# Stick-breaking attention: score banks regrouped from one per head to one per key block, with matching changes in scores, softplus, suffix sums and values

A Trainium2 kernel in Tile, reviewed for correctness before it was run.

## The reference

~~~python
import jax, jax.numpy as jnp
from jax import lax
import numpy as np
D_MODEL = 1024
BATCH = 1
SEQ = 256
DEPTH = 2
N_MIXERS = 2
SB_HEADS = 16
SB_HEAD_DIM = D_MODEL // SB_HEADS
Q_BLOCK = 128
D_RNN = (D_MODEL * 5) // 4
LRU_BLOCKS = 10
LRU_BLOCK_W = D_RNN // LRU_BLOCKS
CONV_W = 4
LRU_C = 8.0
D_FF = ((8 * D_MODEL // 3 + 127) // 128) * 128
N_SUB = 3
MACARON_W = 0.5
EPS = 1e-6
N_SB_LAYERS = (DEPTH + 1) // 2
N_LRU_LAYERS = DEPTH // 2
kernel_name = "hybrid_stickbreak_rglru_macaron_adaln"
def rmsnorm(x, g):
    xf = x.astype(jnp.float32)
    inv = lax.rsqrt(jnp.mean(xf * xf, axis=-1, keepdims=True) + EPS)
    return (xf * inv).astype(x.dtype) * g
def sublayer_input(x, g, mod_j):
    shift, scale, gate = mod_j[:, 0], mod_j[:, 1], mod_j[:, 2]
    h = rmsnorm(x, g) * (1 + scale[:, None, :]) + shift[:, None, :]
    return h, (1 + gate)[:, None, :]
def swiglu(h, w_gu, w_down):
    g, u = jnp.split(h @ w_gu, 2, axis=-1)
    return (jax.nn.silu(g) * u) @ w_down
def stick_breaking_attention(h, w_qkv, w_o):
    B, S, _ = h.shape
    qkv = (h @ w_qkv).reshape(B, S, 3, SB_HEADS, SB_HEAD_DIM)
    qkv = jnp.transpose(qkv, (2, 0, 3, 1, 4)).astype(jnp.float32)
    q = qkv[0] * (SB_HEAD_DIM ** -0.5)
    k, v = qkv[1], qkv[2]
    outs = []
    for blk in range(S // Q_BLOCK):
        t0 = blk * Q_BLOCK
        L = t0 + Q_BLOCK
        z = jnp.einsum('bhqd,bhkd->bhqk', q[:, :, t0:L], k[:, :, :L])
        t_idx = t0 + jnp.arange(Q_BLOCK)
        s_idx = jnp.arange(L)
        mask = s_idx[None, :] < t_idx[:, None]
        log_keep = jnp.where(mask, jax.nn.log_sigmoid(-z), 0.0)
        later = lax.cumsum(log_keep, axis=3, reverse=True) - log_keep
        w = jnp.where(mask, jnp.exp(jax.nn.log_sigmoid(z) + later), 0.0)
        outs.append(jnp.einsum('bhqk,bhkd->bhqd', w, v[:, :, :L]))
    o = jnp.concatenate(outs, axis=2)
    o = jnp.transpose(o, (0, 2, 1, 3)).reshape(B, S, D_MODEL).astype(h.dtype)
    return o @ w_o
def _lin_rec_combine(left, right):
    a1, b1 = left
    a2, b2 = right
    return a1 * a2, a2 * b1 + b2
def rglru_block(h, w_in, conv_w, conv_b, w_r, b_r, w_i, b_i, lam, w_out):
    B, S, _ = h.shape
    gate, xb = jnp.split(h @ w_in, 2, axis=-1)
    xp = jnp.pad(xb, ((0, 0), (CONV_W - 1, 0), (0, 0)))
    xc = conv_b + xp[:, 0:S] * conv_w[0]
    for tap in range(1, CONV_W):
        xc = xc + xp[:, tap:tap + S] * conv_w[tap]
    xblk = xc.reshape(B, S, LRU_BLOCKS, LRU_BLOCK_W)
    r = jax.nn.sigmoid(jnp.einsum('bsnk,nkj->bsnj', xblk, w_r).reshape(B, S, D_RNN) + b_r)
    i = jax.nn.sigmoid(jnp.einsum('bsnk,nkj->bsnj', xblk, w_i).reshape(B, S, D_RNN) + b_i)
    log_a = -LRU_C * r.astype(jnp.float32) * jax.nn.softplus(-lam.astype(jnp.float32))
    a = jnp.exp(log_a)
    b = jnp.sqrt(-jnp.expm1(2.0 * log_a)) * (i * xc).astype(jnp.float32)
    _, hs = lax.associative_scan(_lin_rec_combine, (a, b), axis=1)
    y = jax.nn.gelu(gate) * hs.astype(h.dtype)
    return y @ w_out
def setup_inputs(seed: int = 0) -> dict:
    key = jax.random.key(seed)
    ks = jax.random.split(key, 24)
    D = D_MODEL
    f32 = jnp.float32
    nrm = lambda k, shape, s: jax.random.normal(k, shape, f32) * s
    x = nrm(ks[0], (BATCH, SEQ, D), 1.0)
    c = nrm(ks[1], (BATCH, D), 1.0)
    mod_w = nrm(ks[2], (DEPTH, D, N_SUB * 3 * D), 0.2 * D ** -0.5)
    mod_b = nrm(ks[3], (DEPTH, N_SUB * 3 * D), 0.05)
    norm_g = 1.0 + nrm(ks[4], (DEPTH, N_SUB, D), 0.02)
    ffn_w_gu = nrm(ks[5], (DEPTH, 2, D, 2 * D_FF), D ** -0.5)
    ffn_w_down = nrm(ks[6], (DEPTH, 2, D_FF, D), D_FF ** -0.5)
    sb_w_qkv = nrm(ks[7], (N_SB_LAYERS, D, 3 * D), D ** -0.5)
    sb_w_o = nrm(ks[8], (N_SB_LAYERS, D, D), D ** -0.5)
    lru_w_in = nrm(ks[9], (N_LRU_LAYERS, D, 2 * D_RNN), D ** -0.5)
    lru_conv_w = nrm(ks[10], (N_LRU_LAYERS, CONV_W, D_RNN), CONV_W ** -0.5)
    lru_conv_b = nrm(ks[11], (N_LRU_LAYERS, D_RNN), 0.02)
    lru_w_r = nrm(ks[12], (N_LRU_LAYERS, LRU_BLOCKS, LRU_BLOCK_W, LRU_BLOCK_W), LRU_BLOCK_W ** -0.5)
    lru_b_r = nrm(ks[13], (N_LRU_LAYERS, D_RNN), 0.1)
    lru_w_i = nrm(ks[14], (N_LRU_LAYERS, LRU_BLOCKS, LRU_BLOCK_W, LRU_BLOCK_W), LRU_BLOCK_W ** -0.5)
    lru_b_i = nrm(ks[15], (N_LRU_LAYERS, D_RNN), 0.1)
    a_c = jax.random.uniform(ks[16], (N_LRU_LAYERS, D_RNN), f32, 0.9, 0.999)
    a0 = a_c ** (1.0 / LRU_C)
    lru_lambda = jnp.log(a0) - jnp.log1p(-a0)
    lru_w_out = nrm(ks[17], (N_LRU_LAYERS, D_RNN, D), D_RNN ** -0.5)
    final_norm_g = 1.0 + nrm(ks[18], (D,), 0.02)
    return {"x": x, "c": c, "mod_w": mod_w, "mod_b": mod_b, "norm_g": norm_g,
            "ffn_w_gu": ffn_w_gu, "ffn_w_down": ffn_w_down,
            "sb_w_qkv": sb_w_qkv, "sb_w_o": sb_w_o,
            "lru_w_in": lru_w_in, "lru_conv_w": lru_conv_w, "lru_conv_b": lru_conv_b,
            "lru_w_r": lru_w_r, "lru_b_r": lru_b_r, "lru_w_i": lru_w_i, "lru_b_i": lru_b_i,
            "lru_lambda": lru_lambda, "lru_w_out": lru_w_out, "final_norm_g": final_norm_g}
def reference(x, c, mod_w, mod_b, norm_g, ffn_w_gu, ffn_w_down, sb_w_qkv, sb_w_o,
              lru_w_in, lru_conv_w, lru_conv_b, lru_w_r, lru_b_r, lru_w_i, lru_b_i,
              lru_lambda, lru_w_out, final_norm_g):
    B = x.shape[0]
    c_act = jax.nn.silu(c)
    for layer in range(DEPTH):
        mod = (c_act @ mod_w[layer] + mod_b[layer]).reshape(B, N_SUB, 3, D_MODEL)
        h, g = sublayer_input(x, norm_g[layer, 0], mod[:, 0])
        x = x + MACARON_W * g * swiglu(h, ffn_w_gu[layer, 0], ffn_w_down[layer, 0])
        h, g = sublayer_input(x, norm_g[layer, 1], mod[:, 1])
        j = layer // N_MIXERS
        if layer % N_MIXERS == 0:
            y = stick_breaking_attention(h, sb_w_qkv[j], sb_w_o[j])
        else:
            y = rglru_block(h, lru_w_in[j], lru_conv_w[j], lru_conv_b[j], lru_w_r[j], lru_b_r[j],
                            lru_w_i[j], lru_b_i[j], lru_lambda[j], lru_w_out[j])
        x = x + g * y
        h, g = sublayer_input(x, norm_g[layer, 2], mod[:, 2])
        x = x + MACARON_W * g * swiglu(h, ffn_w_gu[layer, 1], ffn_w_down[layer, 1])
    return rmsnorm(x, final_norm_g)
_drawn_inputs = setup_inputs
def setup_inputs(seed=0):
    import zlib
    import numpy as np
    out = dict(_drawn_inputs(seed))
    spreads = {}
    factors = {'lru_b_r': 8.0, 'lru_b_i': 3.405, 'final_norm_g': 2.909}
    for name, (base, spread) in spreads.items():
        noise = np.random.default_rng([zlib.crc32(name.encode()), seed]).standard_normal(out[name].shape)
        drawn = base * np.exp(spread * noise) if base else spread * noise
        out[name] = __import__('jax').numpy.asarray(drawn.astype(out[name].dtype))
    for name, factor in factors.items():
        out[name] = (out[name] * factor).astype(out[name].dtype)
    return out
~~~

## The kernel before

This version passed the check below.

Parts that the change does not touch are left out, as marked.

~~~python
from contextlib import ExitStack
import concourse.bass as bass
import concourse.tile as tile
from concourse import mybir
from concourse._compat import with_exitstack
F32 = mybir.dt.float32
F32R = mybir.dt.float32r
BF16 = mybir.dt.bfloat16
AF = mybir.ActivationFunctionType
ALU = mybir.AluOpType
PSUM = bass.MemoryType.PSUM
P = 128
T = 256
TX = T + 2
D = 1024
KD = D // P
DFF = 2816
NF = DFF // P
DR = 1280
NR = DR // P
NB = NR // 2
S = 384
EPS = 1e-6
NEG = -1e30
LRU_C = 8.0
MAC = 0.5
CH = 2048
HALF = 1024
SQ = 8
NFIRST = 2
LAT0, RATE0, RATE = 1250.0, 390.0, 360.0
LAT1 = 2050.0
LASTY = 900.0
SMALL = (0,1,3,7)
EARLY, MID, LATE = 4, 3, 9
AHEAD = {(1, 0): 3}
KICK0, COPIED, PLAIN = (1, 4), (7,), 2
HXPAD, HKPAD, ARPAD = 112, 16, 56
SKIP = 1
OFF_NG = 0
OFF_MB = OFF_NG + 6 * KD
OFF_FG = OFF_MB + 2 * 9 * KD
OFF_CW = OFF_FG + KD
OFF_CB = OFF_CW + 4 * NR
OFF_BR = OFF_CB + NR
OFF_BI = OFF_BR + NR
OFF_LAM = OFF_BI + NR
NPAR = OFF_LAM + NR
NP0 = OFF_MB + 3 * KD
TABLES = {
# ... lines 51 to 57 left out
TABLE_NS = 1283.0
CELL = P
LOOK, MARGIN = 6, 500.0
# ... lines 61 to 79 left out
class Buf:
    def __init__(self, space=None, n=1, ap=None, name=""):
        self.space, self.n, self.fixed, self.name = space, n, ap, name
        self.at, self.uses, self.hist, self.all, self.users = None, 0, {}, [], []
# ... lines 84 to 94 left out
LAT = {"PE": 230.0, "ACT": 210.0, "DVE": 170.0, "DMA": 3500.0, "POOL": 200.0}
START = {"PE": 1170.0, "DVE": 2840.0, "ACT": 1960.0, "DMA": 2900.0}
SAME = {"PE": 0.0, "ACT": 140.0, "DVE": 60.0, "DMA": 0.0, "POOL": 100.0}
class Program:
    def __init__(self):
        self.ops, self.loads = [], {}
        self.pe = 0.0
    def op(self, eng, cost, fn, r=(), w=(), after=(), table=None, lat=None):
        o = Op()
        o.eng, o.cost, o.fn, o.table, o.lat = eng, cost, fn, table, lat
# ... lines 105 to 153 left out
    def schedule(self):
# ... lines 155 to 325 left out
        return sorted(order, key=lambda o: o.start)
def c_act(n, psum=False, ptr=0):
    return (51.0 if psum else 93.0) + 0.8333 * n + 93.0 * ptr
def c_dve(n):
    return 68.0 + 1.042 * n
def c_mm(n, passes=3):
    return (432.0 if passes == 4 else 114.0 * passes) * max(n, 256) / 256
def c_dma(n, rate=RATE):
    return n * P * 4 / rate + 20.0
@with_exitstack
def trunk(ctx, tc, xT, cb, par, modw, gu0, gu, wdn, qk, wv, wo, win, wri, wout, out):
# ... lines 337 to 340 left out
    const = ctx.enter_context(tc.tile_pool(name="const", bufs=1))
    psum = ctx.enter_context(tc.tile_pool(name="ps", bufs=1, space=PSUM))
    def f32(ap):
        return ap.bitcast(F32)
    def ring(name, n, cols, dt=F32, pl=const, pitch=0):
        if pitch:
            whole = pl.tile([P, n * pitch], dt, tag=name, name=name)
            tiles = [whole[:, i * pitch : i * pitch + cols] for i in range(n)]
        else:
            tiles = [pl.tile([P, cols], dt, tag=f"{name}{i}", name=f"{name}{i}") for i in range(n)]
# ... lines 351 to 363 left out
    const.tile([P, HXPAD], F32, tag="pad0", name="pad0")
    hxr, _ = ring("hx", 20, TX, F32R, pitch=320)
    const.tile([P, HKPAD], F32, tag="pad2", name="pad2")
# ... lines 367 to 392 left out
    def enter(k):
# ... lines 394 to 399 left out
        pl = st.enter_context(tc.tile_pool(name=f"ph{k}", bufs=1, reuse_waits="tile"))
        tiles = []
        for n, c, dt in zip("rf", phases[k]["size"], phases[k]["dts"]):
            tiles.append(pl.tile([P, c * CELL], dt, name=f"arena{n}{k}") if c else None)
        phase.update(tiles=tiles, stack=st, now=k)
    def fixed(name, cols, dt=F32):
        return const.tile([P, cols], dt, tag=name, name=name)
# ... lines 407 to 450 left out
    def act_dma(dst, src, r, w, lat=2600.0):
        return pr.op("ACT", 60.0, lambda: act.dma_start(dst(), src), r, w, lat=lat)
    def A(o, i, f, n, r, w, table=None, psum=False, ptr=0, after=(), **kw):
        def fn():
            act.activation(o(), i(), f, **{k: (v() if callable(v) else v) for k, v in kw.items()})
# ... lines 456 to 483 left out
    class Acc:
        def __init__(self, name):
            self.b = Buf(banks, name=name)
            self.started = False
        def group(self, part, o, w, wc, xs, xc, stop, parts=(None,), passes=(0, 1, 2)):
            b = self.b
            start = not self.started
# ... lines 491 to 505 left out
    xs_n = [T]
    def group32(acc, part, o, w, wc, x32, xc, n, stop):
        b = acc.b
        start = not acc.started
        acc.started = True
        pr.op("PE", c_mm(n, 4), lambda: pe.matmul(o(b()), wc(w()), xc(x32()), start=start, stop=stop, skip_group_check=True),
              [w, x32] + ([] if start else [(b, "start")]), [(b, part)] + ([(b, "start")] if start else []))
    def group(acc, part, o, w, wc, xs, xc, n, stop, parts=(None,)):
        xs_n[0] = n
        return acc.group(part, o, w, wc, xs, xc, stop, parts)
# ... lines 516 to 542 left out
    def add_square(gen, d):
# ... lines 544 to 552 left out
        else:
            V(lambda: dve.tensor_tensor(a(), a(), q(), ALU.add), T, [q, a], [a])
    def rstd(gen):
        qs = ssq.pop(gen)
        b = Buf(banks)
        sign = 1.0
        if not isinstance(qs, tuple):
# ... lines 560 to 562 left out
            def fn():
                for i in range(2):
                    pe.matmul(b()[:, :T], none_, y[i](), start=i == 0, stop=i == 1)
            pr.op("PE", c_mm(T, 2), fn, list(y), [b])
            qs = ()
        for i, q in enumerate(qs):
            q, c, h, o = (q[0], q[2], q[1], q[2]) if isinstance(q, tuple) and len(q) == 3 else \
                (*(q if isinstance(q, tuple) else (q, slice(0, T))), None, slice(0, T))
            pr.op("PE", c_mm(T, 4), lambda i=i, q=q, c=c, o=o: pe.matmul(
                b()[:, o], ones, q()[:, c], start=i == 0, stop=i == len(qs) - 1, skip_group_check=True),
                [(q, h)] + [b] * (i > 0), [b])
        r = Buf(rmsr)
        o = Buf(rstr)
        A(r, lambda: b()[:, :T], AF.Ln, T, [b], [r], table="lnexp", psum=True, ptr=1, bias=eps_t, scale=sign / D)
        A(o, r, AF.Exp, T, [r], [o], table="lnexp", scale=-0.5)
        return o
    def scaled(gen, d):
        gs, sh = mfin[gen + (1,)], mfin[gen + (0,)]
        hi, lo = Buf(hxr), Buf(hxr)
        gcur.setdefault(gen, []).append((hi, lo))
        c = slice(d, d + 1)
        shc = lambda: sh()[:, c].to_broadcast([P, 2])
        A(lambda: hi()[:, T:], shc, AF.Copy, 2, [(sh, d)], [(hi, 1)])
        V(lambda: dve.tensor_tensor(lo()[:, T:], shc(), f32(hi()[:, T:]), ALU.subtract), 2, [(sh, d), (hi, 1)], [(lo, 1)])
        A(lambda: hi()[:, :T], x[d], AF.Copy, T, [x[d], (gs, d)], [(hi, 0)], ptr=1, scale=lambda: gs()[:, c])
        V(lambda: dve.scalar_tensor_tensor(lo()[:, :T], x[d](), gs()[:, c], f32(hi()[:, :T]), ALU.mult, ALU.subtract), T,
          [x[d], (gs, d), (hi, 0)], [(lo, 0)], ptr=1)
    def norm_chunk(gen, d, q, whole=False):
        gs, sh = mfin[gen + (1,)], mfin[gen + (0,)]
        hp, hi, lo = Buf(hpr), Buf(hxr), Buf(hxr)
        hcur.setdefault(gen, []).append((hi, lo))
        c = slice(d, d + 1)
        V(lambda: dve.scalar_tensor_tensor(hp(), x[d](), gs()[:, c], q(), ALU.mult, ALU.mult), T, [x[d], (gs, d), q], [hp], ptr=1)
        h = None
        if whole:
            h = Buf(hpr)
            A(h, hp, AF.Identity, T, [hp, (sh, d)], [h], ptr=1, bias=lambda: sh()[:, c])
        A(lambda: hi()[:, :T], hp, AF.Identity, T, [hp, (sh, d)], [hi], ptr=1, bias=lambda: sh()[:, c])
        V(lambda: dve.scalar_tensor_tensor(lo()[:, :T], hp(), sh()[:, c], f32(hi()[:, :T]), ALU.add, ALU.subtract), T,
          [hp, (sh, d), hi], [lo], ptr=1)
        return h
# ... lines 604 to 614 left out
    def down(l, s, nxt, srcs, ys, nlast, hook=None, post=None, n32=0, kicks=(0,)):
        accs = [Acc(f"acc_{l}_{s}_{i}") for i in range(5)]
        place = [(accs[d // 2], d % 2) for d in range(7)] + [(accs[4], 0)]
        gate = mfin[l, s, 2]
        n = len(srcs)
        ws = []
        def step(d, k):
# ... lines 622 to 624 left out
            if k < 2 * n32:
                c0 = (k % 2) * D + d * P
                group32(acc, j, o, ws[k], lambda u: u[:, c0 : c0 + P], y, lambda v: v[:, yc], T, False)
            else:
                group(acc, j, o, ws[k], lambda u: u[:, d * P : (d + 1) * P], y, lambda v: v[:, yc], T, k == 2 * n - 1)
        def residual(d):
            acc, j = place[d]
            m = 2 if nxt == "end" and d == KD - 1 else 1
            for h in range(m):
                w, v = slice(h * T // m, (h + 1) * T // m), h if m > 1 else None
                def fn(w=w):
                    dve.scalar_tensor_tensor(x[d]()[:, w], acc.b()[:, j * T + w.start : j * T + w.stop], gate()[:, d : d + 1],
                                             x[d]()[:, w], ALU.mult, ALU.add)
                V(fn, T // m, [(acc.b, j), (gate, d), (x[d], v)], [(x[d], v)], ptr=1)
            if m > 1:
                q = Buf(sqr)
                for h in range(m):
                    w = slice(h * T // m, (h + 1) * T // m)
                    A(lambda w=w: q()[:, w], lambda w=w: x[d]()[:, w], AF.Square, T // m, [(x[d], h)], [(q, h)])
                    ssq[nxt] += ((q, h, w),)
# ... lines 645 to 650 left out
        for c in range(n):
# ... lines 652 to 655 left out
            else:
                ws += load(srcs[c], CH, f"dn_{l}_{s}_{c}")
            if hook is not None and c < n - nlast - SKIP:
                hook(c)
            if c < n - nlast:
                for d in range(KD):
                    for k in (2 * c, 2 * c + 1):
                        step(d, k)
                        if d == 0 and k == 2 * c and c in kicks:
                            kick_op(*place[d])
            if post is not None:
                post(c)
        for ds in ((0, 1), (2, 3), (4, 5), (6,), (7,)):
# ... lines 669 to 671 left out
            for d in ds:
                residual(d)
    def up(acc, ws, gen, kick=False):
        for k in range(KD):
            for g in range(2):
                c0 = (k % 4) * 256 + g * P
                h = hkick[gen] if kick and k == 0 and gen in hkick else hcur[gen][k]
                group(acc, (g, 0), lambda b, g=g: b[:, g * T : (g + 1) * T], ws[k // 4],
                      lambda u, c0=c0: u[:, c0 : c0 + P], h, lambda v: v[:, :T], T, k == KD - 1)
    def kick_op(acc, j, key=None):
        b = acc.b
        pr.op("PE", 130.0, lambda: pe.matmul(b()[:, j * T : j * T + 64], zero[:, :P], ident[:, :64], start=False, stop=False,
                                             skip_group_check=True), [(b, "start")], [(b, j if key is None else key)])
    def up_first(gen, ws, scale=(1.0, 1.0)):
        gx = gcur.pop(gen)
        accs = {}
        for i, w in enumerate(ws):
            accs[i] = [Acc(f"first_{gen}_{i}_{g}") for g in range(2)]
            for k in range(KD):
# ... lines 691 to 701 left out
        norm(gen, q)
        for i in range(len(ws)):
            yield [evict(i, g) for g in range(2)]
    def swiglu_tile(acc, y):
        b = acc.b
        sg, a = Buf(sgr), Buf(ar)
        A(sg, lambda: b()[:, :T], AF.Silu, T, [(b, (0, 0))], [sg], table="silu", psum=True)
        V(lambda: dve.tensor_tensor(a(), b()[:, T:], sg(), ALU.mult), T, [(b, (1, 0)), sg], [a])
        split(y, a, T)
# ... lines 711 to 713 left out
    def ffn(l, s, nxt, hook):
        j = 2 * l + (s == 2)
        if j == 0:
            rows, F = new_phase(88, 30, (F32, F32))
        else:
            R, _ = new_phase(2 * NF * 2 + AHEAD.get((l, s), 0) * 9, 0)
# ... lines 720 to 724 left out
        if j == 0:
# ... lines 726 to 730 left out
            def early(k, w):
                if k == KD:
                    return
                last[:] = [mod_tile(0, 0, w, k, last, LAT0 if k < 3 + w else LAT1, RATE0, Buf(rows, 8), [gbias] if k == w == 0 else [])]
                m, f = mraw[0, 0, w], mfin[0, 0, w]
                mk, fk = (lambda: m()[:, k : k + 1]), (lambda: f()[:, k : k + 1])
# ... lines 737 to 739 left out
                else:
                    A(fk, mk, AF.Identity, 1, [(m, k), (pars, 0)], [(f, k)], ptr=1, bias=lambda: col(boff + k))
            def plain_group(acc, g, raw, part, c0):
                b, start = acc.b, g == 0
                acc.started = True
                pr.op("PE", c_mm(T, 4), lambda: pe.matmul(b()[:, g * T : (g + 1) * T], raw()[:, c0 : c0 + P], h0(),
                                                          start=start, stop=False, skip_group_check=True),
                      [(raw, part), h0] + ([] if start else [(b, "start")]),
                      [(b, (g, 0))] + ([(b, "start")] if start else []))
            xq, xq_parts = Buf(F, 14, name="xq"), (range(1, 2), range(2, 4), range(4, KD))
            def normed(ks, after=()):
                d0, n = ks[0], len(ks)
                pr.op("DVE", c_dve(n * T), lambda: dve.tensor_tensor(
                    (xq()[:, (d0 - 1) * T : (d0 - 1 + n) * T]).rearrange("p (d t) -> p d t", d=n),
                    xall[:, d0 * T : (d0 + n) * T].rearrange("p (d t) -> p d t", d=n),
                    q().unsqueeze(1).to_broadcast([P, n, T]), ALU.mult), [x[d] for d in ks] + [q], [(xq, d0)], after)
            def first_chunk(k):
                part = [ks[0] for ks in xq_parts if k in ks][0]
                gs, sh = mfin[0, 0, 1], mfin[0, 0, 0]
                hp, hi, lo = Buf(hpr), Buf(hxr), Buf(hxr)
                hcur.setdefault((0, 0), []).append((hi, lo))
                xk = lambda: (xq()[:, (k - 1) * T : k * T])
                for o in (lambda: hi()[:, :T], hp):
                    copied = A(o, xk, AF.Identity, T, [(xq, part), (gs, k), (sh, k)], [hp if o is hp else hi], ptr=2,
                      scale=lambda: gs()[:, k : k + 1], bias=lambda: sh()[:, k : k + 1])
                V(lambda: dve.tensor_tensor(lo()[:, :T], hp(), f32(hi()[:, :T]), ALU.subtract), T, [hp, hi], [lo])
# ... lines 766 to 768 left out
            for k in range(KD):
# ... lines 770 to 790 left out
                for f in range(SQ):
                    h = other if other and f == 2 else hcur[0, 0][k]
                    for g in range(2):
                        i, c0 = divmod((f * 2 + g) * P, size)
# ... lines 795 to 797 left out
                        group(accs[f], (g, 0), lambda b, g=g: b[:, g * T : (g + 1) * T], ws[i],
                              lambda u, c0=c0: u[:, c0 : c0 + P], h, lambda v: v[:, :T], T, k == KD - 1)
                        if k in KICK0 and f == g == 0:
                            kick_op(accs[f], 0, (0, 0))
            chained(lambda: pars()[:, NP0:], par, NPAR - NP0, [(pars, 1)])
            R, _ = new_phase(2 * NF * 2, 0)
# ... lines 804 to 806 left out
        else:
            f0 = NFIRST
            def first_out(g, gr, gc, u, ur, uc):
                sg, a = Buf(sgr), Buf(ar)
                A(sg, g, AF.Silu, T, [g, gr], [sg], table="silu", ptr=1, bias=gc)
                V(lambda: dve.scalar_tensor_tensor(a(), u(), uc(), sg(), ALU.add, ALU.mult), T, [u, ur, sg], [a], ptr=1)
                split(tile_out(), a, T)
            for (g, gr, gc), (u, ur, uc) in up_first((l, s), [load(gu[j, f], CH, f"gu_{j}_{f}") for f in range(f0)]):
                first_out(g, gr, gc, u, ur, uc)
        for f in range(f0, NF):
            hook(f)
            acc = Acc(f"g_{j}_{f}")
            up(acc, load(gu[j, f], CH, f"gu_{j}_{f}", chained if j == 0 and f == f0 else None), (l, s), f == (f0 + 1 if j == 0 else f0))
            swiglu_tile(acc, tile_out())
        down(l, s, nxt, [wdn[j, :, 2 * c : 2 * c + 2, :].rearrange("p k d -> p (k d)") for c in range(NF // 2)],
             lambda k: (ys[k], slice(0, T)), 2, lambda c: hook(NF + 2 * c), kicks=())
    def attention(l, s, nxt, hook):
        R, F = new_phase(88, 24)
        A(lam, lambda: col(OFF_LAM, NR), AF.Abs, NR, [pars], [lam], after=[pr.last_pe])
        A(lam, lam, AF.Exp, NR, [lam], [lam], table="lnexp", scale=-1.0)
        A(lam, lam, AF.Ln, NR, [lam], [lam], table="lnexp", bias=1.0)
        V(lambda: dve.tensor_scalar(nlam(), col(OFF_LAM, NR), -1.0, 0.0, ALU.mult, ALU.max), NR, [pars], [nlam])
        V(lambda: dve.tensor_tensor(lam(), lam(), nlam(), ALU.add), NR, [lam, nlam], [lam])
        V(lambda: dve.tensor_scalar(nsp(), lam(), -LRU_C, None, ALU.mult), NR, [lam], [nsp])
        V(lambda: dve.tensor_scalar(psp(), lam(), LRU_C, None, ALU.mult), NR, [lam], [psp])
        vs, qs, zs, ws_, os_, firsts = {}, {}, {}, {}, {}, []
        def v_load(fp):
            vs[fp] = (Acc(f"v{fp}"), load(wv[fp], CH, f"v{fp}", kind=Moving))
        def v_mm(fp):
            acc, w = vs[fp]
            b = acc.b
            for k in range(KD):
                for tb in range(2):
                    c0 = (k % 4) * 256
                    hh, hl = hcur[l, s][k]
                    wh, wl = w[k // 4]
                    start = not acc.started
                    acc.started = True
                    def fn(start=start, k=k, tb=tb, hh=hh, hl=hl, wh=wh, wl=wl, c0=c0, b=b):
                        o = b()[:, tb * T : (tb + 1) * T]
                        for n, (u, v) in enumerate(((hh, wh), (hh, wl), (hl, wh))):
                            pe.matmul(o, u()[:, tb * P : (tb + 1) * P], v()[:, c0 : c0 + 256], start=start and n == 0,
                                      stop=k == KD - 1 and n == 2, skip_group_check=True)
                    pr.op("PE", c_mm(T), fn, [wh, wl, hh, hl] + ([] if start else [(b, "start")]),
                          [(b, tb)] + ([(b, "start")] if start else []))
                    if fp and k == tb == 0:
                        kick_op(acc, 0, 0)
        def v_out(fp):
            acc, _ = vs[fp]
            b = acc.b
            y = Buf(R, 4, name=f"vh{fp}"), Buf(R, 4, name=f"vl{fp}")
            rd = [(b, 0), (b, 1)]
            A(y[0], b, AF.Copy, 512, rd, [y[0]], psum=True)
            V(lambda: dve.tensor_tensor(y[1](), b(), f32(y[0]()), ALU.subtract), 512, rd + [y[0]], [y[1]])
            vs[fp] = y
        def q_load(f):
            return load(qk[f], CH, f"qk{f}")
        def q_proj(f):
            if f == 0:
                firsts.append(up_first((l, s), [q_load(i) for i in range(NFIRST)], (0.125, 1.0)))
            y = qs[f] = Buf(R, 4, name=f"qh{f}"), Buf(R, 4, name=f"ql{f}")
            if f < NFIRST:
                def put(g, t, rd, c):
                    cols = slice(g * T, (g + 1) * T)
                    A(lambda: y[0]()[:, cols], t, AF.Identity, T, [t, rd], [(y[0], g)], ptr=1, bias=c)
                    V(lambda: dve.scalar_tensor_tensor(y[1]()[:, cols], t(), c(), f32(y[0]()[:, cols]), ALU.add,
                                                       ALU.subtract), T, [t, rd, (y[0], g)], [(y[1], g)])
                for g, v in enumerate(next(firsts[0])):
                    put(g, *v)
                return
            acc = Acc(f"qk{f}")
            up(acc, q_load(f), (l, s), True)
            def put2(g, scale):
                b, rd = acc.b, (acc.b, (g, 0))
                cols = slice(g * T, (g + 1) * T)
                A(lambda: y[0]()[:, cols], lambda: b()[:, cols], AF.Copy, T, [rd], [(y[0], g)], psum=True, scale=scale)
                V(lambda: dve.scalar_tensor_tensor(y[1]()[:, cols], b()[:, cols], scale, f32(y[0]()[:, cols]), ALU.mult,
                                                   ALU.subtract), T, [rd, (y[0], g)], [(y[1], g)])
            for g in range(2):
                put2(g, (0.125, 1.0)[g])
        W2 = 2 * S
        BL = (slice(0, T), slice(T, S))
        def blk(ap, i):
            return ap.rearrange("p (e s) -> p e s", e=2)[:, :, BL[i]]
        def hd(ap, e):
            return ap[:, e * S : (e + 1) * S]
        def scores(fs):
            ops = []
            for f in fs:
                qh, ql = qs.pop(f)
                zs[f] = Buf(banks), Buf(banks)
                def masked(b):
                    def fn():
                        diag = b().rearrange("p (e t) -> p e t", e=2)[:, :, :P]
                        pe.matmul(diag, ident, mask.rearrange("p (e t) -> p e t", e=2), start=True, stop=False,
                                  skip_group_check=True)
                    pr.op("PE", c_mm(T, 1), fn, [], [b])
                def products(zb=zs[f], qh=qh, ql=ql):
                    for i, (kc, qc) in enumerate(((slice(T, T + P), slice(0, T)), (slice(T + P, 2 * T), slice(P, T)))):
                        for n, (v, w) in enumerate(((qh, qh), (qh, ql), (ql, qh))):
                            for e in range(2):
                                rows = slice(e * 64, (e + 1) * 64)
                                pe.matmul(zb[e]()[:, BL[i]], v()[rows, kc], w()[rows, qc], start=False,
                                          stop=i == 1 and n == 2, skip_group_check=True)
                for e in range(2):
                    masked(zs[f][e])
                ops.append((products, [qh, ql], list(zs[f])))
            def whole():
                for fn, _, _ in ops:
                    fn()
            pr.op("PE", 460.0 + 510.0 * len(fs), whole, [q for _, r, _ in ops for q in r], [z for _, _, w in ops for z in w])
            for f in fs:
                softplus(f)
        def softplus(f):
            u = Buf(F, 6, name=f"u{f}")
            for e in range(2):
                A(lambda e=e: hd(u(), e), lambda b=zs[f][e]: b()[:, :S], AF.Abs, S, [zs[f][e]], [(u, e)], psum=True)
            A(u, u, AF.Exp, W2, [u], [u], table="lnexp", scale=-1.0)
            A(u, u, AF.Ln, W2, [u], [u], table="lnexp", bias=1.0)
            for e in range(2):
                V(lambda e=e, b=zs[f][e]: dve.scalar_tensor_tensor(hd(u(), e), b()[:, :S], 0.0, hd(u(), e), ALU.max, ALU.add),
                  S, [zs[f][e], (u, e)], [(u, e)])
            y = ws_[f] = Buf(R, 6, name=f"sh{f}"), Buf(R, 6, name=f"sl{f}")
            split(y, u, W2)
        def sums(f):
            sp_ = ws_.pop(f)
            w = Buf(F, 6, name=f"w{f}")
            def head(e):
                b = zs[f][e]
                def fn():
                    for j, q in enumerate(sp_):
                        pe.matmul(b()[:, :S], ntri, hd(q(), e), start=False, stop=False, skip_group_check=True)
                        pe.matmul(b()[:, P:T], none_, hd(q(), e)[:, T:], start=False, stop=j == 1, skip_group_check=True)
                pr.op("PE", c_mm(S, 2) + c_mm(P, 2), fn, list(sp_), [b])
                A(lambda: hd(w(), e), lambda: b()[:, :S], AF.Exp, S, [b], [(w, e)], table="lnexp", psum=True)
            for e in range(2):
                head(e)
            zs.pop(f)
            y = os_[f] = Buf(R, 6, name=f"wh{f}"), Buf(R, 6, name=f"wl{f}")
            split(y, w, W2)
        def values(f):
            wh, wl = os_.pop(f)
            vh, vl = vs[f // 2]
            b = Buf(banks)
            def fn():
                for tb in range(2):
                    vc = slice(tb * T + (f % 2) * P, tb * T + (f % 2 + 1) * P)
                    o = b() if tb == 0 else b().rearrange("p (e t) -> p e t", e=2)[:, :, P:]
                    for i, (u, v) in enumerate(((vh, wh), (vh, wl), (vl, wh))):
                        pe.matmul(o, u()[:, vc], blk(v(), tb), start=tb == 0 and i == 0, stop=i == 2,
                                  skip_group_check=True)
            pr.op("PE", c_mm(512) + c_mm(T), fn, [vh, vl, wh, wl], [b])
            oh, ol = os_[f] = Buf(R, 2, name=f"oh{f}"), Buf(R, 2, name=f"ol{f}")
            for e in range(2):
                rows = slice(e * 64, (e + 1) * 64)
                bi = lambda e=e, rows=rows: b()[rows, e * T : (e + 1) * T]
                A(lambda rows=rows: oh()[rows, :], bi, AF.Copy, T, [b], [(oh, e)], psum=True)
                V(lambda rows=rows, bi=bi: dve.tensor_tensor(ol()[rows, :], bi(), f32(oh()[rows, :]), ALU.subtract), T,
                  [b, (oh, e)], [(ol, e)])
        def v_proj(fp):
            v_load(fp)
            v_mm(fp)
            v_out(fp)
        def q(f):
            hook(f)
            q_proj(f)
        q(0)
        v_proj(0)
        q(1)
        scores((0, 1))
        v_proj(1)
        q(2)
        sums(0)
        q(3)
        sums(1)
        scores((2, 3))
        values(0)
        v_proj(2)
        q(4)
        sums(2)
        values(1)
        q(5)
        sums(3)
        scores((4, 5))
        q(6)
        values(2)
        sums(4)
        q(7)
        values(3)
        sums(5)
        scores((6, 7))
        v_proj(3)
        values(4)
        sums(6)
        values(5)
# ... lines 1002 to 1006 left out
        down(l, s, nxt, [wo[:, 2 * c : 2 * c + 2, :].rearrange("p k d -> p (k d)") for c in range(4)],
             lambda k: (os_[k], slice(0, T)), 2, lambda c: hook(8 + c), tail, kicks=())
    def rglru(l, s, nxt):
        N32 = 0
        KEEP, TAPACT, SQACT = 2, False, (4,)
        R, F = new_phase(8 * (NB - N32), 86 - 4 * KEEP)
        xc, rr, th, gt, sig, wg, firsts = {}, {}, {}, {}, [], {}, []
        def of(t, n):
            return t[n // 2], n % 2, slice((n % 2) * T, (n % 2 + 1) * T)
        def conv(n, evict=None, acc=None):
            if n % 2 == 0:
# ... lines 1018 to 1023 left out
            else:
                b, o = acc.b, (n % 2) * T
                src, rd, own = (lambda a, m: b()[:, o : o + m]), [(b, (n % 2, 0))], False
            if TAPACT or acc is not None:
                A(lambda: c()[:, cs], lambda: src(0, T), AF.Identity, T, rd + [pars], [(c, e)], ptr=2, psum=acc is not None,
                  scale=lambda: col(OFF_CW + 3 * NR + n), bias=lambda: col(OFF_CB + n))
            else:
                V(lambda: dve.tensor_scalar(c()[:, cs], src(0, T), col(OFF_CW + 3 * NR + n), col(OFF_CB + n), ALU.mult,
                                            ALU.add), T, rd + [pars], [(c, e)], ptr=2)
            for tap in range(3):
                back = 3 - tap
                z = 0 if own else back
                def fn(tap=tap, back=back, z=z):
                    u = c()[:, e * T + z : (e + 1) * T]
                    dve.scalar_tensor_tensor(u, src(back, T - z), col(OFF_CW + tap * NR + n), u, ALU.mult, ALU.add)
                V(fn, T, rd + [pars, (c, e)], [(c, e)], ptr=1)
        def gates(n):
# ... lines 1041 to 1050 left out
            for g in range(2):
                c0 = (n % 4) * 256 + g * P
                b, start = acc.b, g == 0
                pr.op("PE", c_mm(T, 4), lambda g=g, c0=c0, start=start: pe.matmul(
                    b()[:, g * T : (g + 1) * T], w()[:, c0 : c0 + P], c()[:, cs], start=start, stop=True,
                    skip_group_check=True), [w, (c, e)] + ([] if start else [(b, "start")]),
                    [(b, g)] + ([(b, "start")] if start else []))
            i = Buf(sgr)
            sig.append(A(lambda: r()[:, cs], lambda: b()[:, :T], AF.Sigmoid, T, [(b, 0), pars], [(r, e)], table="sig",
                         psum=True, ptr=1, bias=lambda: col(OFF_BR + n)))
            sig.append(A(i, lambda: b()[:, T:], AF.Sigmoid, T, [(b, 1), pars], [i], table="sig", psum=True, ptr=1,
                         bias=lambda: col(OFF_BI + n)))
            sig.append(A(lambda: t()[:, cs], lambda: r()[:, cs], AF.Tanh, T, [(r, e), psp], [(t, e)], table="sig", ptr=1,
                         scale=lambda: psp()[:, n : n + 1]))
            V(lambda: dve.tensor_tensor(c()[:, cs], c()[:, cs], i(), ALU.mult), T, [(c, e), i], [(c, e)])
# ... lines 1066 to 1081 left out
        def gate_proj(n2):
# ... lines 1083 to 1088 left out
            g = gt[n2] = Buf(F, 4)
            A(g, b, AF.Copy, 2 * T, [(b, (0, 0)), (b, (1, 0))], [g], psum=True)
        for n2 in range(NB):
            xb_proj(n2)
# ... lines 1093 to 1099 left out
        def decay(n2):
            r, t, q = rr[n2], th[n2], Buf(F, 4)
            for e in range(2):
                n, cs = 2 * n2 + e, slice(e * T, (e + 1) * T)
                exps.append(A(lambda cs=cs: r()[:, cs], lambda cs=cs: r()[:, cs], AF.Exp, T, [(r, e), nsp], [(r, e)],
                              table="exp", ptr=1, scale=lambda n=n: nsp()[:, n : n + 1], after=sig))
            if n2 in SQACT:
                A(q, r, AF.Square, 2 * T, [(r, 0), (r, 1)], [q])
            else:
                V(lambda: dve.tensor_tensor(q(), r(), r(), ALU.mult), 2 * T, [(r, 0), (r, 1)], [q])
            tt = [(t, 0), (t, 1)]
            V(lambda: dve.scalar_tensor_tensor(t(), q(), 1.0, t(), ALU.add, ALU.mult), 2 * T, [q] + tt, tt)
        def scan(n2):
            r, t, c = rr[n2], th[n2], xc[n2]
            tt, cc = [(t, 0), (t, 1)], [(c, 0), (c, 1)]
            sqs.append(A(t, t, AF.Sqrt, 2 * T, tt, tt, table="sqrt", after=exps))
            V(lambda: dve.tensor_tensor(c(), c(), t(), ALU.mult), 2 * T, cc + tt, cc)
            for e in range(2):
                cs = slice(e * T, (e + 1) * T)
                V(lambda cs=cs: dve.tensor_tensor_scan(t()[:, cs], r()[:, cs], c()[:, cs], 0.0, ALU.mult, ALU.add), T,
                  [(c, e), (r, e)], [(t, e)], 600.0)
        def output(n2):
            g, t = gt[n2], th[n2]
            tt = [(t, 0), (t, 1)]
            if n2 >= NB - KEEP:
                b, g = g, rr[n2]
                rg = [(g, 0), (g, 1)]
                A(g, b, AF.Gelu_apprx_tanh, 2 * T, [(b, (0, 0)), (b, (1, 0))], rg, table="gelu", psum=True, after=sqs)
            else:
                rg = [g]
                A(g, g, AF.Gelu_apprx_tanh, 2 * T, [g], [g], table="gelu", after=sqs)
            V(lambda: dve.tensor_tensor(t(), t(), g(), ALU.mult), 2 * T, tt + rg, tt)
            if n2 < N32:
# ... lines 1133 to 1138 left out
            for e in range(2):
                ys.append((y, slice(e * T, (e + 1) * T)))
        for n2 in range(NB):
            decay(n2)
# ... lines 1143 to 1166 left out
    def warm(n, after=()):
        def fn():
            for _ in range(n):
                pe.matmul(spare()[:, :T], zero[:, :P], zero, start=True, stop=True, skip_group_check=True)
        pr.op("PE", n * 109.0, fn, [], [spare], after)
    def first_loads(F):
        c, b = Buf(modr), [Buf(banks), Buf(banks)]
        act_dma(lambda: c()[:1, :], cb, [], [c], 300.0)
        def cond(h, after=()):
            cs = slice(h * 512, (h + 1) * 512)
            A(lambda: cact()[:, cs], b[h], AF.Silu, 512, [b[h]], [(cact, h)], table="silu", psum=True, after=after)
        warm(EARLY)
        for h in range(2):
            cs = slice(h * 512, (h + 1) * 512)
            pr.op("PE", 1870.0, lambda h=h, cs=cs: pe.matmul(b[h]()[:, :], ones[:1, :], c()[:1, cs], start=True, stop=True),
                  [c], [b[h]])
        cond(0)
        warm(MID, [pr.last_pe])
        pairs = []
        for h, (scalar_, vector_, extra) in enumerate(((0, 2, 0), (2, 0, NP0))):
            d = 4 * h
            a0, n = d * T, 4 * T + extra
# ... lines 1189 to 1198 left out
            p = Buf(F, 4)
            V(lambda sq=sq, p=p: dve.tensor_tensor(p(), sq()[:, : 2 * T], sq()[:, 2 * T :], ALU.add), 2 * T,
              [(sq, "V"), (sq, scalar_), (sq, scalar_ + 1)], [p])
            if h == 0:
                pairs += [(p, slice(0, T)), (p, slice(T, 2 * T))]
            else:
                one = Buf(F, 2)
                fold = V(lambda p=p: dve.tensor_tensor(one(), p()[:, :T], p()[:, T:], ALU.add), T, [p], [one])
                pairs.append((one, slice(0, T)))
        ssq[0, 0] = tuple(pairs)
        pr.op("DVE", 80.0, lambda: dve.scalar_tensor_tensor(gbias(), col(OFF_MB + KD, KD), 1.0, col(OFF_NG, KD), ALU.add,
                                                            ALU.mult), [(pars, 0)], [gbias], [fold])
    parts = [(0, 0, 2), (0, 1, 1), (0, 1, 0), (0, 1, 2), (0, 2, 1), (0, 2, 0), (0, 2, 2)]
    parts += [(1, i, w) for i in range(3) for w in (1, 0, 2)]
    todo = [(key, t) for key in parts for t in range(KD)]
    rate = {0: (1.25, SQ, 30), 1: (1.5, 0, 8), 2: (1.3, 0, 32), 3: (1.3, 0, 32)}
    due = {0: 24, 1: 48, 2: 72, 3: len(todo)}
    def hook(ph):
        r, lo, hi = rate[ph]
        done = [0.0]
        def fn(pos):
            if pos < lo:
                return
            done[0] += r * (pos - done[1] if len(done) > 1 else 1)
            done[1:] = [pos]
            while todo and (done[0] >= 1.0 or (pos >= hi and len(parts) * KD - len(todo) < due[ph])):
                done[0] -= 1.0
                key, t = todo.pop(0)
# ... lines 1227 to 1272 left out
_INS = ["xT", "cb", "par", "modw", "gu0", "gu", "wdn", "qk", "wv", "wo", "win", "wri", "wout"]
def kernel(**inputs):
# ... lines 1275 to 1277 left out
    laid = _layout({k: np.asarray(v) for k, v in inputs.items()})
    nc = bacc.Bacc("TRN2", target_bir_lowering=False, num_devices=1, dynamic_dma_scratch_size=2048)
    arrays, args = {}, []
    for name in _INS:
        a = laid[name]
        arrays[f"in_{name}"] = a
        args.append(nc.dram_tensor(f"in_{name}", a.shape, mybir.dt.from_np(a.dtype), kind="ExternalInput").ap())
    args.append(nc.dram_tensor("out_0", (P, KD, T), F32, kind="ExternalOutput").ap())
# ... lines 1286 to 1291 left out
~~~

## The change

Each head pair `f` keeps two PSUM banks for its transposed scores. They are now split by key block instead of by head: bank 0 holds both heads against keys 0–127 (512 columns), bank 1 both heads against keys 128–255 (256 columns). The suffix-sum products then run as wide matmuls over both heads, and the cross-block sum becomes one 256-column product per split half instead of two 128-column ones. As the two heads use different row halves of the PE array and now share a bank, `whole` interleaves two head pairs so that neighbouring matmuls write different banks.

~~~diff
--- before.py
+++ after.py
@@ -884,64 +884,75 @@
                                                    ALU.subtract), T, [rd, (y[0], g)], [(y[1], g)])
             for g in range(2):
                 put2(g, (0.125, 1.0)[g])
         W2 = 2 * S
-        BL = (slice(0, T), slice(T, S))
+        BL = (slice(0, 2 * T), slice(2 * T, 2 * S))
+        NC = (2 * T, T)
         def blk(ap, i):
-            return ap.rearrange("p (e s) -> p e s", e=2)[:, :, BL[i]]
-        def hd(ap, e):
-            return ap[:, e * S : (e + 1) * S]
+            return ap[:, BL[i]]
+        def first(ap):
+            return ap.rearrange("p (e t) -> p e t", e=2)[:, :, :P]
+        def second(ap):
+            return ap.rearrange("p (e t) -> p e t", e=2)[:, :, P:]
         def scores(fs):
             ops = []
             for f in fs:
                 qh, ql = qs.pop(f)
                 zs[f] = Buf(banks), Buf(banks)
-                def masked(b):
+                def masked(b, i):
                     def fn():
-                        diag = b().rearrange("p (e t) -> p e t", e=2)[:, :, :P]
-                        pe.matmul(diag, ident, mask.rearrange("p (e t) -> p e t", e=2), start=True, stop=False,
-                                  skip_group_check=True)
+                        diag, m = b()[:, :T], mask
+                        if i == 0:
+                            diag, m = first(b()), mask.rearrange("p (e t) -> p e t", e=2)
+                        pe.matmul(diag, ident, m, start=True, stop=False, skip_group_check=True)
                     pr.op("PE", c_mm(T, 1), fn, [], [b])
-                def products(zb=zs[f], qh=qh, ql=ql):
-                    for i, (kc, qc) in enumerate(((slice(T, T + P), slice(0, T)), (slice(T + P, 2 * T), slice(P, T)))):
-                        for n, (v, w) in enumerate(((qh, qh), (qh, ql), (ql, qh))):
+                for i in range(2):
+                    masked(zs[f][i], i)
+                ops.append((zs[f], qh, ql))
+            def product(pair, e, i, n):
+                zb, qh, ql = pair
+                kc, qc = ((slice(T, T + P), slice(0, T)), (slice(T + P, 2 * T), slice(P, T)))[i]
+                v, w = ((qh, qh), (qh, ql), (ql, qh))[n]
+                rows, m = slice(e * 64, (e + 1) * 64), NC[i] // 2
+                pe.matmul(zb[i]()[:, e * m : (e + 1) * m], v()[rows, kc], w()[rows, qc], start=False,
+                          stop=e == 1 and n == 2, skip_group_check=True)
+            def whole():
+                for turn in range(2):
+                    for i in range(2):
+                        for n in range(3):
                             for e in range(2):
-                                rows = slice(e * 64, (e + 1) * 64)
-                                pe.matmul(zb[e]()[:, BL[i]], v()[rows, kc], w()[rows, qc], start=False,
-                                          stop=i == 1 and n == 2, skip_group_check=True)
-                for e in range(2):
-                    masked(zs[f][e])
-                ops.append((products, [qh, ql], list(zs[f])))
-            def whole():
-                for fn, _, _ in ops:
-                    fn()
-            pr.op("PE", 460.0 + 510.0 * len(fs), whole, [q for _, r, _ in ops for q in r], [z for _, _, w in ops for z in w])
+                                product(ops[turn ^ e], e, i, n)
+            pr.op("PE", 460.0 + 510.0 * len(fs), whole, [q for _, h, l_ in ops for q in (h, l_)], [z for zb, _, _ in ops for z in zb])
             for f in fs:
                 softplus(f)
         def softplus(f):
             u = Buf(F, 6, name=f"u{f}")
-            for e in range(2):
-                A(lambda e=e: hd(u(), e), lambda b=zs[f][e]: b()[:, :S], AF.Abs, S, [zs[f][e]], [(u, e)], psum=True)
+            for i in range(2):
+                A(lambda i=i: blk(u(), i), lambda i=i, b=zs[f][i]: b()[:, : NC[i]], AF.Abs, NC[i], [zs[f][i]], [(u, i)], psum=True)
             A(u, u, AF.Exp, W2, [u], [u], table="lnexp", scale=-1.0)
             A(u, u, AF.Ln, W2, [u], [u], table="lnexp", bias=1.0)
-            for e in range(2):
-                V(lambda e=e, b=zs[f][e]: dve.scalar_tensor_tensor(hd(u(), e), b()[:, :S], 0.0, hd(u(), e), ALU.max, ALU.add),
-                  S, [zs[f][e], (u, e)], [(u, e)])
+            for i in range(2):
+                V(lambda i=i, b=zs[f][i]: dve.scalar_tensor_tensor(blk(u(), i), b()[:, : NC[i]], 0.0, blk(u(), i), ALU.max,
+                                                                   ALU.add),
+                  NC[i], [zs[f][i], (u, i)], [(u, i)])
             y = ws_[f] = Buf(R, 6, name=f"sh{f}"), Buf(R, 6, name=f"sl{f}")
             split(y, u, W2)
         def sums(f):
             sp_ = ws_.pop(f)
             w = Buf(F, 6, name=f"w{f}")
-            def head(e):
-                b = zs[f][e]
+            def part(i):
+                b = zs[f][i]
                 def fn():
                     for j, q in enumerate(sp_):
-                        pe.matmul(b()[:, :S], ntri, hd(q(), e), start=False, stop=False, skip_group_check=True)
-                        pe.matmul(b()[:, P:T], none_, hd(q(), e)[:, T:], start=False, stop=j == 1, skip_group_check=True)
-                pr.op("PE", c_mm(S, 2) + c_mm(P, 2), fn, list(sp_), [b])
-                A(lambda: hd(w(), e), lambda: b()[:, :S], AF.Exp, S, [b], [(w, e)], table="lnexp", psum=True)
-            for e in range(2):
-                head(e)
+                        pe.matmul(b()[:, : NC[i]], ntri, blk(q(), i), start=False, stop=i == j == 1, skip_group_check=True)
+                    if i == 0:
+                        for j, q in enumerate(sp_):
+                            pe.matmul(second(b()), none_, q()[:, BL[1]].rearrange("p (e t) -> p e t", e=2),
+                                      start=False, stop=j == 1, skip_group_check=True)
+                pr.op("PE", c_mm(NC[i], 2) + c_mm(T, 2) * (i == 0), fn, list(sp_), [b])
+                A(lambda: blk(w(), i), lambda: b()[:, : NC[i]], AF.Exp, NC[i], [b], [(w, i)], table="lnexp", psum=True)
+            for i in range(2):
+                part(i)
             zs.pop(f)
             y = os_[f] = Buf(R, 6, name=f"wh{f}"), Buf(R, 6, name=f"wl{f}")
             split(y, w, W2)
         def values(f):
@@ -950,11 +961,14 @@
             b = Buf(banks)
             def fn():
                 for tb in range(2):
                     vc = slice(tb * T + (f % 2) * P, tb * T + (f % 2 + 1) * P)
-                    o = b() if tb == 0 else b().rearrange("p (e t) -> p e t", e=2)[:, :, P:]
+                    o = b() if tb == 0 else second(b())
                     for i, (u, v) in enumerate(((vh, wh), (vh, wl), (vl, wh))):
-                        pe.matmul(o, u()[:, vc], blk(v(), tb), start=tb == 0 and i == 0, stop=i == 2,
+                        m = blk(v(), tb)
+                        if tb:
+                            m = m.rearrange("p (e t) -> p e t", e=2)
+                        pe.matmul(o, u()[:, vc], m, start=tb == 0 and i == 0, stop=i == 2,
                                   skip_group_check=True)
             pr.op("PE", c_mm(512) + c_mm(T), fn, [vh, vl, wh, wl], [b])
             oh, ol = os_[f] = Buf(R, 2, name=f"oh{f}"), Buf(R, 2, name=f"ol{f}")
             for e in range(2):
~~~

## The check

The check is the build for the chip, then a run in the instruction-level simulator with its race detector on. The run must end, and the outputs must be finite and agree with the reference within bounds. The ways it can end:

A. it passes
B. a data race: two accesses to the same memory (SBUF, PSUM or DRAM) that nothing orders, a PSUM bank conflict among them
C. a semaphore race: a wait that different increments can meet, or an increment or clear that is not ordered with a wait and can change what the wait sees
D. deadlock or hang: instructions wait on each other for ever, whether the build finds the cycle, the simulator stops, or the run times out
E. NaN or inf turns up in an output or on the way
F. wrong values: finite, but they differ from the reference by more than the check allows
G. a read of memory that was never written or still holds another tile's data, or an access out of bounds
H. the build refuses the kernel: no space, an operand or instruction that the hardware rules do not allow, or a check of the builder such as low-precision accumulation
I. the chip stops the program with an error

## The review, before the run

**Row halves and banks (least trusted).** Head `e` contracts over `rows = slice(e * 64, (e + 1) * 64)`, so e=0 and e=1 matmuls sit on different row tiles and may overlap. The Trainium skill's PSUM page says different row tiles must not write one bank × quadrant at the same time. Before, `zb[e]` kept them apart. Now `zb[i]` is shared, and `product(ops[turn ^ e], e, i, n)` must do it.
- In turn 0, e=0 writes only banks of `ops[0]` and e=1 only banks of `ops[1]`. Turn 1 swaps them. The four (pair, head) combinations are each covered once for every `i` and `n`.
- At the seam, the last matmul of turn 0 (e=1) writes `zs[f1][1]`. The first of turn 1 (e=0) writes `zs[f1][0]`, which the other row tile last touched seven issues earlier.
- The next matmul (e=1) writes `zs[f0][0]`, also long idle. Matmuls start and finish in program order, so no two overlapping ones share a bank.
- `ops[turn ^ e]` needs two entries, and every call passes two: `(0, 1)`, `(2, 3)`, `(4, 5)`, `(6, 7)`.

**Written bits.** `masked` issues `start=True` once per bank, before any product.
- Bank 0: `first(b())` is columns 0–127 and 256–383, the diagonal blocks of both heads. Columns 128–255 and 384–511 have clear bits, so the first product overwrites them and the rest accumulate.
- Bank 1: `b()[:, :T]` is 256 columns, both heads' diagonal blocks. The two mask halves served the two diagonal blocks before, and both have the same strict triangle.
- No second `start` hits an open bank.

**Stop flags.** For `ops[1]`, `stop=e == 1 and n == 2` fires in turn 0, and turn 1 then adds e=0 without a stop. The flag has no arithmetic effect, and `skip_group_check=True` is set. The old `sums` already accumulated after a stop and read columns whose last matmul had none.

**Product indices.** `m = NC[i] // 2` is 256 or 128. `qc` is 256 wide for i=0 and 128 for i=1. Output columns `e * m` are disjoint and end at 512 or 256.

**Softplus.** `u` has 6 cells, 768 columns. `BL` cuts it into 0–511 and 512–767, matching `NC = (512, 256)`. Every column read was written. Each V takes one PSUM input. Lambdas bind `i` and `b` by default arguments.

**Sums.** `ntri` runs over 512 or 256 moving columns, within one bank. `second(b())` is columns 128–255 and 384–511, queries 128–255 of both heads. `q()[:, BL[1]]` split by `e` is the same queries against keys 128–255. That equals the old `b()[:, P:T]` product per head. `i == j == 1` parses as intended. `zs.pop(f)` follows capture of `b`.

**Values.** For tb=0 the moving operand is 512 contiguous columns in (e, t) order, matching `b()`. For tb=1 both sides are [P, 2, 128]. The later reads at `e * T` still find head `e`.

**Ordering across engines.** PE → ACT/DVE → PE on each `zs` bank is still declared whole-bank (`[zs[f][i]]`, `[b]`) and Tile derives the waits from the accesses. `u` and `w` parts 0 and 1 are disjoint ranges, and whole-buffer users name the whole buffer.

**Space and schedule.** There are still two banks per `f`, and `u`, `w`, `sh`, `sl`, `wh`, `wl` keep 6 cells each. Only costs shift, so the custom scheduler may reorder work, a small risk that the omitted lines leave open.

**Names and numerics.** No shown line still uses `hd`. Accumulation order changes only slightly. The masked -1e30 path is unchanged.

Chances: A 83%, B 6%, C 1%, D 2%, E 1%, F 3%, G 1%, H 2%, I 1%.

Forecast: A

## The result

The version failed with a data race.

~~~text
PsumBankConflict: PSUM bank conflict (core 0): PE WRITE(bank2_65) and the earlier PE WRITE(bank2_65) both use PSUM bank 2, partitions 0-31, and nothing orders them: the earlier instruction is PE instruction #1795 and engine PE is only synchronized with PE instructions through #1766. PSUM collision: two Tensor Engine matmuls from different row tiles (stationary operands at SBUF partitions 64 and 0, tiling mode 64x128) write the same PSUM bank quadrant (partitions 0-127 and 0-127) without ordering. The PE array runs different row tiles of one tiling mode concurrently; on trn2 this is NRT error 1004 (PSUM_COLLISION) at 4 or more fp32 columns per matmul and silently wrong sums at 1-2 columns. Order the two with a semaphore wait, or put them on different banks. (neuron-cc's scheduler fences such pairs, in a pass concourse does not run; Tile serializes the accesses to each PSUM bank.)
Prior Instruction I-2572 :  PE Matmult out=[dt.float32@bank2_65_set+256:[[512, 128], [1, 256]]] in=[dt.float32r@arenar2_2441_set+722944:[[11264, 64], [1, 256]], dt.float32r@arenar2_2441_set+723712:[[11264, 64], [1, 128]]] start_tensor_calc=False stop_tensor_calc=True tile_size=(64, 128) tile_position=(64, 0) 
Current Instruction I-2579 :  PE Matmult out=[dt.float32@bank2_65_set:[[512, 128], [1, 256]]] in=[dt.float32r@arenar2_2441_set+2048:[[11264, 64], [1, 256]], dt.float32r@arenar2_2441_set+2304:[[11264, 64], [1, 128]]] start_tensor_calc=False stop_tensor_calc=False tile_size=(64, 128) tile_position=(0, 0) 
~~~

## Why

**The fault.** Two lines of `product` and `whole` cause it together. `pe.matmul(zb[i]()[:, e * m : (e + 1) * m], v()[rows, kc], w()[rows, qc], ...)` chooses the bank by key block `i` and the row half by head `e`. Both row halves of the PE array therefore write every score bank. `product(ops[turn ^ e], e, i, n)` keeps the halves apart only within a turn. When `turn` goes from 0 to 1 they swap banks, and no wait stands between the turns.

**Identifying the pair.** The message fits one pair of calls.
- The prior matmul has its operands at partition 64, so e = 1. It writes 256 columns at offset 256, so i = 0. Its stop flag is true, so n = 2.
- Its offsets confirm this. With the row pitch of 11264, 64 rows make 720896, so the moving operand lies at 2048 and the stationary one at 2816. Taking off the 256 where `kc` begins puts `ql` at 2560 and `qh` at 2048, which is `(ql, qh)`.
- The current matmul has its operands at partition 0, so e = 0. It writes 256 columns at offset 0, so i = 0. Its moving operand is at 2048 and its stationary at 2304 = 2048 + 256, both in the same `qh`. That is n = 0, for the same head pair.
- For one pair, e = 1 comes before e = 0 only for `ops[1]`: turn 0 gives it to e = 1 and turn 1 to e = 0.

**Counting.** A turn issues 2 × 3 × 2 = 12 matmuls. Numbered from 0, turn 0 with i = 0, n = 2, e = 1 is issue 5, and turn 1 with i = 0, n = 0, e = 0 is issue 12. They are seven apart, as are I-2572 and I-2579. Issue 12 is the first of turn 1, and it meets the bank that row half 64 filled in turn 0. The detector finds PE synchronised with itself only through #1766, while the earlier write is #1795, so nothing orders the two. That they write different columns does not help, because the conflict goes by bank and quadrant.

**Why the old version passed.** There `pe.matmul(zb[e]()[:, BL[i]], ...)` gave each row half its own bank, so the products of a score group never brought both row halves to one bank.

**Repair.** None is shown. The message offers two ways.
- Order the two with a semaphore wait. One wait on PE between turn 0 and turn 1, for the last matmul of turn 0, would cover all four banks that turn 1 hands to the other row half, since matmuls complete in program order. Not run.
- Use different banks. Going back to `zb[e]` is the layout that passed, but it gives up the wide matmuls. A bank per head and key block would also separate them, at four banks per `f` instead of two; one `scores` call would then hold all eight PSUM banks, so it may not fit. Not run.

Either way cures the fault rather than hiding it. Splitting `whole` into two `pr.op` calls cannot be counted as a cure by itself, since nothing shown says that adds a wait.

**Lines with no part in it.** `masked`, `softplus`, `sums` and `values` do not split the contraction into row halves. The stop flags and interleaved column ranges play no part either.

**Not settled.** The evidence does not say which of the four `scores` calls this was, or why no wait was made although the message says that Tile serializes accesses to each bank. The run stopped here, so the new values were never compared. The remaining bank hand-overs in turn 1 have the same shape, but none was reported.

## On a chip

The hazard is real on trn2: the Trainium skill's page "PSUM — Partial Sum Buffer" records measured error 1004 when two row tiles of one tiling mode write one bank quadrant with 4 or more fp32 columns, and these matmuls write 256. Whether these two would truly overlap with six matmuls issued between them is not shown, so harm in this instance is possible but unproven.

## The review in hindsight

The review went to the right place and named the very pair: "The first of turn 1 (e=0) writes `zs[f1][0]`, which the other row tile last touched seven issues earlier." It then closed the matter with "Matmuls start and finish in program order, so no two overlapping ones share a bank." That took distance in the instruction stream for an ordering. Program order was also all that the printed code puts between the row halves at the other hand-overs of turn 1, and the PSUM page it cited leaves synchronising row tiles to software.

The check runs with a race detector, which for two such matmuls asks for a wait or an explicit drain between them, not for elapsed time. `whole` is one `fn` of 24 matmuls that writes no wait of its own, and `turn ^ e` swaps both heads' banks half way through. Those lines show, before any run, a hand-over for which an order still had to be found. The review also relied on "Tile derives the waits from the accesses" for PE against other engines and never asked whether a wait arises between two PE writes. Case B got 6%.

The identification of the masks, columns and key blocks was not contradicted, but the run ended before values were compared.

## What to carry to other kernels

When matmuls contract over part of the partitions, list for each PSUM bank every row tile that writes it, over the whole sequence and not only between neighbours. If two row tiles of one tiling mode share a bank quadrant, look for a semaphore wait or an explicit drain between them; other matmuls issued in between are not an order, and disjoint columns do not help. Regrouping banks by a different index, or interleaving with a swap half way, is the kind of change that can create such a hand-over.
